# A change to a kernel

A Trainium2 kernel in raw Bass. Each change is traced through the code before it is run; then its result is given, and at the end why.

## The inputs

From the reference program:

~~~python
D_MODEL = 1024
BATCH = 1
SEQ = 512
DEPTH = 1
CHUNK = 64
N_META = 16
Q_BLOCK = 128
ROPE_THETA = 10000.0
EPS = 1e-6
NEG_INF = -1e30
BIG_ID = 2 ** 30
DIFF_HEADS = 4
DIFF_HEAD_DIM = 64
DIFF_V_DIM = 2 * DIFF_HEAD_DIM
DIFF_QK_WIDTH = DIFF_HEADS * 2 * DIFF_HEAD_DIM
DIFF_WIDTH = DIFF_HEADS * DIFF_V_DIM
FOX_HEADS = 8
FOX_HEAD_DIM = 64
FOX_WIDTH = FOX_HEADS * FOX_HEAD_DIM
DQ_OFF = 0
DK_OFF = DQ_OFF + DIFF_QK_WIDTH
DV_OFF = DK_OFF + DIFF_QK_WIDTH
FQ_OFF = DV_OFF + DIFF_WIDTH
FK_OFF = FQ_OFF + FOX_WIDTH
FV_OFF = FK_OFF + FOX_WIDTH
FF_OFF = FV_OFF + FOX_WIDTH
GA_OFF = FF_OFF + FOX_HEADS
GB_OFF = GA_OFF + D_MODEL
IN_COLS = GB_OFF + D_MODEL
PEER_HEADS = 8
PEER_N_KEYS = 128
PEER_N_EXPERTS = PEER_N_KEYS * PEER_N_KEYS
PEER_KEY_DIM = 256
PEER_HALF = PEER_KEY_DIM // 2
PEER_TOPK = 16
PEER_TOKEN_BLOCK = 256
kernel_name = "hybrid_diff_fox_peer_block"
_drawn_inputs = setup_inputs
def setup_inputs(seed: int = 0) -> dict:
    key = jax.random.key(seed)
    ks = jax.random.split(key, 20)
    f32 = jnp.float32
    nrm = lambda k, shape, s: jax.random.normal(k, shape, f32) * s
    gain = lambda k, shape: 1.0 + 0.05 * jax.random.normal(k, shape, f32)
    return {
        "x": jax.random.normal(ks[0], (BATCH, SEQ, D_MODEL), f32),
        "meta_tokens": nrm(ks[1], (N_META, D_MODEL), 1.0),
        "norm_mix_g": gain(ks[2], (DEPTH, D_MODEL)),
        "w_in": nrm(ks[3], (DEPTH, D_MODEL, IN_COLS), D_MODEL ** -0.5),
        "b_gate": nrm(ks[4], (DEPTH, 2 * D_MODEL), 0.02),
        "b_forget": 3.0 + nrm(ks[5], (DEPTH, FOX_HEADS), 0.1),
        "diff_qnorm_g": gain(ks[6], (DEPTH, DIFF_HEAD_DIM)),
        "diff_knorm_g": gain(ks[7], (DEPTH, DIFF_HEAD_DIM)),
        "diff_lambda": nrm(ks[8], (DEPTH, 4, DIFF_HEAD_DIM), 0.1),
        "diff_subln_g": gain(ks[9], (DEPTH, DIFF_V_DIM)),
        "fox_qnorm_g": gain(ks[10], (DEPTH, FOX_HEAD_DIM)),
        "fox_knorm_g": gain(ks[11], (DEPTH, FOX_HEAD_DIM)),
        "w_branch_diff": nrm(ks[12], (DEPTH, DIFF_WIDTH, D_MODEL), DIFF_WIDTH ** -0.5),
        "w_branch_fox": nrm(ks[13], (DEPTH, FOX_WIDTH, D_MODEL), FOX_WIDTH ** -0.5),
        "w_out": nrm(ks[14], (DEPTH, D_MODEL, D_MODEL), D_MODEL ** -0.5),
        "norm_ffn_g": gain(ks[15], (DEPTH, D_MODEL)),
        "peer_w_q": nrm(ks[16], (DEPTH, D_MODEL, PEER_HEADS * PEER_KEY_DIM), D_MODEL ** -0.5),
        "peer_subkeys": nrm(ks[17], (DEPTH, PEER_HEADS, 2, PEER_N_KEYS, PEER_HALF), PEER_HALF ** -0.5),
        "peer_u": nrm(ks[18], (DEPTH, PEER_N_EXPERTS, D_MODEL), D_MODEL ** -0.5),
        "peer_v": nrm(ks[19], (DEPTH, PEER_N_EXPERTS, D_MODEL), 0.5),
    }
def setup_inputs(seed=0):
    import zlib
    import numpy as np
    out = dict(_drawn_inputs(seed))
    spreads = {}
    factors = {'b_gate': 3.981, 'fox_qnorm_g': 2.925, 'fox_knorm_g': 2.909}
    for name, (base, spread) in spreads.items():
        noise = np.random.default_rng([zlib.crc32(name.encode()), seed]).standard_normal(out[name].shape)
        drawn = base * np.exp(spread * noise) if base else spread * noise
        out[name] = __import__('jax').numpy.asarray(drawn.astype(out[name].dtype))
    for name, factor in factors.items():
        out[name] = (out[name] * factor).astype(out[name].dtype)
    return out
~~~

## The kernel

This version passes the check below. Parts that the changes do not touch are left out, as marked.

~~~python
from contextlib import ExitStack
import concourse.bass as bass
from concourse import mybir
ALU = mybir.AluOpType
ACT = mybir.ActivationFunctionType
AX = mybir.AxisListType
F32 = mybir.dt.float32
F32R = mybir.dt.float32r
BF16 = mybir.dt.bfloat16
U32 = mybir.dt.uint32
P = 128
D = 1024
KD = D // P
SEQ = 512
N_META = 16
NT = SEQ // P
KEYS = SEQ + N_META
# ... lines 18 to 21 left out
DH, DV, DPAIRS = 64, 128, 4
N_DIFF, N_FOX = 4, 8
W = 512
DQ, DK, DVO, FQ, FK, FV = (i * W for i in range(6))
FF = 6 * W
GATES = FF + N_FOX
PH, NKEYS, TOPK = 8, 128, 16
SLOTS = PH * TOPK
WSLOTS = 4
WK = 2
GT = 32
GBLK = SEQ // GT
G4 = 4
HOTS = 4
AHEAD = 2
EB = 4
NB = NKEYS // EB
LOWEST = -3.0e38
MASKED = -1.0e30
C_ID, C_TRI, C_MASKD, C_MASKF, C_W = 0, P, 2 * P, 3 * P, 4 * P
K_MIXG, K_FQG, K_FKG, K_SUB, K_ROW0, K_ROW1, K_LSEL, K_LNEG, K_FFNG = 0, 8, 9, 10, 11, 12, 13, 21, 29
K_W = 37
R_QG, R_KG, R_LAM, R_W = 0, DH, 2 * DH, 6 * DH
def build(nc, x, meta, w_in, b_gate, b_forget, w_bd, w_bf, w_out, w_pq, subkeys_t, u_t, v,
          table, cols, rows, rope, gate_map, out):
    with ExitStack() as ctx:
        def sb(name, shape, dt=F32):
# ... lines 49 to 55 stand in the diff
        def carve(names, at=0):
            for name, n in names:
                spans[name] = arena[:, at:at + n]
                at += n
            assert at <= h2T_at
# ... lines 61 to 72 stand in the diff
        at = {}
        end = 0
        for name, n in (("u", EB * D), ("u_hi", EB * D), ("h_hi", KD * SEQ), ("w0", EB * SEQ), ("w_hi0", EB * SEQ),
                        ("w1", EB * SEQ), ("w_hi1", EB * SEQ), ("v0", EB * W), ("v_hi0", EB * W), ("v1", EB * W),
                        ("v_hi1", EB * W), ("g0", EB * SEQ), ("g1", EB * SEQ)):
            at[name] = end
            end += n
        assert end <= h2T_at
        u_whole = over("u_whole", at["u"], [EB, KD, P])
        u_lo = over("u_lo", at["u"], [EB, KD, P], F32R)
        u_hi = over("u_hi", at["u_hi"], [EB, KD, P], F32R)
        h_hi = over("h_hi", at["h_hi"], [KD, SEQ], F32R)
        h_lo = over("h_lo", h2T_at, [KD, SEQ], F32R)
        w_whole = [over(f"w_whole{i}", at[f"w{i}"], [EB, SEQ]) for i in range(2)]
        w_lo = [over(f"w_lo{i}", at[f"w{i}"], [EB, SEQ], F32R) for i in range(2)]
        w_hi = [over(f"w_hi{i}", at[f"w_hi{i}"], [EB, SEQ], F32R) for i in range(2)]
        v_whole = [over(f"v_whole{i}", at[f"v{i}"], [EB, W]) for i in range(2)]
        v_lo = [over(f"v_lo{i}", at[f"v{i}"], [EB, W], F32R) for i in range(2)]
        v_hi = [over(f"v_hi{i}", at[f"v_hi{i}"], [EB, W], F32R) for i in range(2)]
        gates = [over(f"gates{i}", at[f"g{i}"], [GBLK, EB, GT]) for i in range(2)]
        h2T = arena[:, h2T_at:h2T_at + KD * SEQ].rearrange("p (k q) -> p k q", k=KD)
        hs = sb("hs", [P, NT, D])
        ropeC = sb("ropeC", [P, 2, NT + 1, DH])
# ... lines 96 to 112 left out
        nmax = sb("nmax", [P, 16])
# ... lines 114 to 117 left out
        slot = sb("slot", [P, 3, P])
        iota16 = sb("iota16", [P, TOPK])
        iota128 = sb("iota128", [P, NKEYS])
        gsum = sb("gsum", [P, 2, PH])
        v_t = v.rearrange("(b j p) n -> b p j n", j=EB, p=P)
        gate_map_t = gate_map.rearrange("b p (n e) t -> n p b (e t)", e=EB)
        xn = [work[:, 0:D], work[:, D:2 * D]]
        xin = [gbuf[:, i, :, :].rearrange("p e t -> p (e t)")[:, 0:D] for i in range(2)]
        xsq = gbuf[:, 0, :, :].rearrange("p e t -> p (e t)")[:, D:2 * D]
        heads = [work[:, 0:W], work[:, 5120:5120 + W]]
        qT = [work[:, 512:1024].rearrange("p (j q) -> p j q", j=DPAIRS),
              work[:, 1024:1536].rearrange("p (j q) -> p j q", j=DPAIRS)]
        qraw = work[:, 1536:2048]
        qA = work[:, 2048:2560]
        probs = [work[:, 1536 + i * KEYS:1536 + (i + 1) * KEYS] for i in range(4)]
        PT = [work[:, 3648 + i * 640:3648 + (i + 1) * 640] for i in range(2)]
        ya, yb = work[:, 5120:5632], work[:, 5632:6144]
        ysq = work[:, 0:W]
        tg = work[:, 0:2048].rearrange("p (n w) -> p n w", n=4)
        merged = work[:, 2048:3072]
        mT = work[:, 3072:4096].rearrange("p (k q) -> p k q", k=KD)
# ... lines 139 to 165 stand in the diff
        Y = ctx.enter_context(nc.psum_tensor("Y", [P, D], F32))
        def bank(i):
            return SC[:, i * W:(i + 1) * W]
        def part_bank(o):
            return (TR[:, :], OV[:, :], Y[:, 0:W], Y[:, W:2 * W])[o % 4]
        def meta_T(c):
            b = (c % 2) * 2 * W
# ... lines 173 to 176 left out
        w_in_sem = [sem(f"w_landed{i}") for i in range(WSLOTS)]
        chunk_done = sem("chunk_done")
# ... lines 179 to 217 left out
        merged_ready = sem("merged_ready")
        mT_psum = sem("mT_psum")
        mT_ready = sem("mT_ready")
        hs_ready = sem("hs_ready")
# ... lines 222 to 229 stand in the diff
        gate_shift = sem("gate_shift")
        gate_exp = sem("gate_exp")
        route_ready = sem("route_ready")
        slot_psum = sem("slot_psum")
        slot_ready = sem("slot_ready")
# ... lines 235 to 237 left out
        gmap_copied = sem("gmap_copied")
# ... lines 239 to 257 left out
        KV = [DK, FK, DVO, FV]
        tiles = [(s * P, P) for s in range(NT)] + [(SEQ, N_META)]
        NKT = len(tiles)
        PASSES = [(NT, 0), (1, 2, 3)]
# ... lines 262 to 295 stand in the diff
            first_chunk[key] = len(all_chunks)
            all_chunks.extend(v[:, k:k + WK, c0:c0 + W] for k in range(0, k_tiles, WK))
        for k, t, a in order:
            if k == "kv":
                add_group((k, a), w_in, KV[a[1]], KD)
            elif k == "q":
                add_group((k, t, a), w_in, (DQ, FQ)[a], KD)
            elif k == "gate":
                add_group((k, t, a), w_in, GATES + a * W, KD)
            elif k == "branch":
                add_group((k, t, a), (w_bd, w_bf)[a // 2], (a % 2) * W, 4)
            elif k == "out":
                add_group((k, t, a), w_out, a * W, KD)
            elif k == "pq":
                add_group((k, t, a), w_pq, a * W, KD)
        def group_done(k_tiles, *key):
            return first_chunk[key] + k_tiles // WK
        def kv_item(p, g, i):
            return (0 if p == 0 else 4 * len(PASSES[0])) + g * len(PASSES[p]) + i
        def kv_bank(p, g, i):
            return kv_item(p, g, i) % 4
        head_items = []
        for k, t, a in order:
            if k == "kv" and a[1] < 2:
                head_items += [("k", a[0], a[1], i) for i in range(len(PASSES[a[0]]))]
            elif k == "q":
                head_items.append(("q", t, a))
        head_no = {key: n for n, key in enumerate(head_items)}
        V_ITEMS = [0, 2 * len(PASSES[0])]
        def wait_kv(eng, p, g, i):
# ... lines 326 to 328 left out
            else:
                eng.wait_ge(chunk_done, group_done(KD, "kv", (p, g)))
        N_LOADS = 13
        CONSTS = 16 * N_LOADS
        N_GROUPS = SEQ // G4
        token_order = [NT, 0, 1, 2, 3]
        block = ctx.enter_context(nc.Block())
        @block.sync
        def _(sp):
            def load_x(i, t):
                c0, r = tiles[t]
                src = x[c0:c0 + r, :] if t < NT else meta
                sp.dma_start(xin[i % 2][0:r, :], src).then_inc(x_in[i % 2], 16)
            def load_chunk(n):
                if n >= WSLOTS:
                    sp.wait_ge(chunk_done, n - WSLOTS + 1)
                sp.dma_start(wring[:, n % WSLOTS, :, :], all_chunks[n]).then_inc(w_in_sem[n % WSLOTS], 16)
            load_x(0, token_order[0])
            load_x(1, token_order[1])
            consts = [(small[:, :], cols), (ident[:, :], table[:, 0:2 * P]),
                      (work[:, 2048:2048 + 2 * P], table[:, 2 * P:C_W]),
                      (ropeC[:, 0, :, :], rope[:, :, 0:DH]), (ropeS[:, 0, :, :], rope[:, :, DH:2 * DH]),
                      (work[:, 4096:4096 + R_W], rows),
                      (subk[:, :, :], subkeys_t),
                      (wf[:, :, :], w_in[:, FF:FF + N_FOX].rearrange("(k p) n -> p k n", p=P)),
                      (bf[:, :], b_forget)]
            consts += [(bgate[32 * n:32 * n + 1, :], b_gate[:, n * W:(n + 1) * W]) for n in range(4)]
            assert len(consts) == N_LOADS
            for dst, src in consts:
                sp.dma_start(dst, src).then_inc(consts_in, 16)
            for n in range(WSLOTS):
                load_chunk(n)
            for i in range(2, NKT):
                sp.wait_ge(xn_ready, i - 1)
                load_x(i, token_order[i])
            for t in range(NT):
                sp.dma_start(hs[:, t, :], x[t * P:(t + 1) * P, :]).then_inc(res_in, 16)
            for n in range(WSLOTS, len(all_chunks)):
                load_chunk(n)
            def load_u(b, j):
                if not (isinstance(b, int) and b == 0):
                    sp.wait_ge(pre_ready, b * EB + (j + 1 - EB))
                sp.dma_start(u_whole[:, j, :, :], u_t[b * EB + j]).then_inc(u_landed[j], 16)
            def load_v(b, h):
                if not (isinstance(b, int) and b == 0):
                    sp.wait_ge(part_ready, b * (2 * NT) + (NT * (h + 1) - 2 * NT))
                sp.dma_start(v_whole[h], v_t[b][:, :, h * W:(h + 1) * W]).then_inc(v_landed[h], 16)
            def load_g(b, parity):
                if not (isinstance(b, int) and b < 2):
                    sp.wait_ge(w_gated, b * EB - EB)
                sp.dma_start(gates[parity].rearrange("p b j t -> p b (j t)"), gate_map_t[b]).then_inc(g_landed[parity], 16)
# ... lines 380 to 389 left out
            sp.wait_ge(chunk_done, group_done(KD, "gate", NT - 1, 3))
# ... lines 391 to 394 left out
            sp.wait_ge(slot_ready, NT)
            load_v(0, 0)
            for i in range(2):
                sp.wait_ge(gmap_stored[i], 16 * (GBLK // 2))
# ... lines 399 to 409 left out
            for t in range(NT):
                sp.wait_ge(part_added, 2 * NT * NB - NT + t + 1)
                sp.dma_start(out[t * P:(t + 1) * P, :], hs[:, t, :]).then_inc(out_stored, 16)
            sp.wait_ge(out_stored, 16 * NT)
        @block.tensor
        def _(pe):
            idm = ident[:, 0:P]
            tri = ident[:, P:2 * P]
            def use_chunks(key, k_tiles, lhs, acc, bias=None):
                if bias is not None:
                    nc.tensor.matmul(acc, *bias, start=True, stop=False)
                for j in range(k_tiles // WK):
                    n = first_chunk[key] + j
                    pe.wait_ge(w_in_sem[n % WSLOTS], 16 * (n // WSLOTS + 1))
                    for i in range(WK):
                        k = j * WK + i
                        mm = nc.tensor.matmul(acc, lhs(k), wring[:, n % WSLOTS, i, :],
                                              start=(k == 0 and bias is None), stop=(k == k_tiles - 1))
                    mm.then_inc(chunk_done, 1)
            def turn(dst, src, r=P):
                for j in range(src.shape[-1] // P):
                    mm = nc.tensor.transpose(dst[:, j * P:j * P + r], src[0:r, j * P:(j + 1) * P], ident[0:r, 0:r])
                return mm
            def headsT(key, r):
                i = head_no[key]
                pe.wait_ge(heads_ready, i + 1)
                if i >= 1:
                    pe.wait_ge(qk_ready, i)
                turn(TR, heads[i % 2], r).then_inc(headsT_ready, 1)
            def kv(t, a):
                p, g = a
                key_tiles = PASSES[p]
                for j in range(KD // WK):
                    n = first_chunk[("kv", a)] + j
                    pe.wait_ge(w_in_sem[n % WSLOTS], 16 * (n // WSLOTS + 1))
                    for i, s in enumerate(key_tiles):
                        c0, r = tiles[s]
                        m = kv_item(p, g, i)
                        first = kv_item(p, 0, 0)
# ... lines 449 to 454 left out
                        for b in range(WK):
                            k = j * WK + b
                            mm = nc.tensor.matmul(bank(m % 4)[0:r, :], hT[:, k, c0:c0 + r],
                                                  wring[:, n % WSLOTS, b, :], start=(k == 0), stop=(k == KD - 1))
                        if i == len(key_tiles) - 1:
                            mm.then_inc(chunk_done, 1)
                        elif j == KD // WK - 1:
                            mm.then_inc(kv_ready, 1)
# ... lines 463 to 466 left out
            def forget(t, p):
                pe.wait_ge(qk_ready, head_no[("k", p, 1, len(PASSES[p]) - 1)] + 1)
                for s in PASSES[p]:
                    c0, r = tiles[s]
                    o = TR[0:r, s * N_FOX:(s + 1) * N_FOX]
                    nc.tensor.matmul(o, ones[0:1, 0:r], bf[:, :], start=True, stop=False)
                    for k in range(KD):
                        mm = nc.tensor.matmul(o, hT[:, k, c0:c0 + r], wf[:, k, :], start=False, stop=(k == KD - 1))
                mm.then_inc(f_ready, 1)
                pe.wait_ge(logf_ready, p + 1)
                for s in PASSES[p]:
                    r = tiles[s][1]
                    o = TR[0:r, s * N_FOX:(s + 1) * N_FOX]
                    if s == NT:
                        mm = nc.tensor.matmul(o, tri[0:N_META, 0:N_META], logf[0:N_META, NT, :], start=True, stop=True)
                        continue
                    nc.tensor.matmul(o, ones[0:N_META, :], logf[0:N_META, NT, :], start=True, stop=False)
                    for b in range(s):
                        nc.tensor.matmul(o, ones[:, :], logf[:, b, :], start=False, stop=False)
                    mm = nc.tensor.matmul(o, tri, logf[:, s, :], start=False, stop=True)
                mm.then_inc(cum_ready, 1)
                pe.wait_ge(cum_copied, p + 1)
                for i, s in enumerate(PASSES[p]):
                    r = tiles[s][1]
                    mm = nc.tensor.transpose(TR[0:16, i * P:i * P + r], cum2[0:r, s, :], ident[0:r, 0:r])
                mm.then_inc(cumT_ready, 1)
            def q(t, g):
                if g == 0 and t < 2:
                    pe.wait_ge(v_copied, 2 * sum(len(x_) for x_ in PASSES[0:t + 1]))
                use_chunks(("q", t, g), KD, lambda k: hT[:, k, t * P:(t + 1) * P], bank(g))
            def qT_(t, g):
                headsT(("q", t, g), P)
            def scores(t, c):
                n, nk = 16 * t + c, (t + 1) * P
                if c >= 2:
                    pe.wait_ge(exp_ready, n - 1)
# ... lines 503 to 508 left out
                b = (c % 2) * 2 * W
# ... lines 510 to 514 left out
                mm = nc.tensor.matmul(accm, query, kT[lo:lo + DH, int(fox), g // 2, SEQ:KEYS], start=True,
                                      stop=not fox)
                if fox:
                    mm = nc.tensor.matmul(accm, decL[g // 4][:, g % 4, :], decR[:, SEQ:KEYS], start=False, stop=True)
                mm.then_inc(scores_ready, 1)
            def probsT(t, u):
# ... lines 521 to 529 left out
                turn(TR, pr[:, 0:nk])
                nc.tensor.transpose(meta_T(c), pr[:, nk:nk + N_META], idm).then_inc(PT_ready, 1)
            def pv(t, u):
# ... lines 533 to 540 left out
                o = OV[:, h * wv:(h + 1) * wv]
                pt = PT[u % 2]
                for s in range(t + 1):
                    nc.tensor.matmul(o, pt[:, s * P:(s + 1) * P], V[:, int(fox), s, h * wv:(h + 1) * wv],
                                     start=(s == 0), stop=False)
                nc.tensor.matmul(o, pt[0:N_META, SEQ:SEQ + P], V[0:N_META, int(fox), NT, h * wv:(h + 1) * wv],
                                 start=False, stop=True).then_inc(pv_done, 1)
            def unit(t, u):
# ... lines 549 to 556 stand in the diff
                    if u >= 1:
                        pv(t, u - 1)
                    probsT(t, u)
                    return
                if u == N_DIFF:
# ... lines 562 to 568 left out
            def heads_out(t, _):
                pv(t, 11)
            def gate_(t, n):
                use_chunks(("gate", t, n), KD, lambda k: hT[:, k, t * P:(t + 1) * P], bank(n),
                           (ones[32 * n:32 * n + 1, :], bgate[32 * n:32 * n + 1, :]))
            def yT_(t, b):
# ... lines 575 to 579 left out
                turn(TR, (ya, yb)[b]).then_inc(yT_psum, 1)
            def branch(t, n):
# ... lines 582 to 584 left out
                use_chunks(("branch", t, n), 4, lambda k: yT[:, b, k, :], bank(n))
            def merge(t, _):
                pe.wait_ge(merged_ready, 2 * t + 2)
                turn(SC, merged).then_inc(mT_psum, 1)
            def out_(t, n):
                pe.wait_ge(mT_ready, t + 1)
                use_chunks(("out", t, n), KD, lambda k: mT[:, k, :], bank(2 + n))
            def h2T_(t, _):
# ... lines 593 to 618 stand in the diff
                    n = t * (P // G4) + m
                    pe.wait_ge(hot2_ready, n + 1)
                    pe.wait_ge(hot1_ready, n + 1)
                    if n >= 2:
                        pe.wait_ge(gmap_copied, n - 1)
                    for i in range(G4):
                        y0 = (n % 2) * W + i * P
                        mm = nc.tensor.matmul(Y[:, y0:y0 + P], onehot[:, n % HOTS, i, 1, :], onehot[:, n % HOTS, i, 0, :],
                                              start=True, stop=True)
                    mm.then_inc(gmap_psum, 1)
            def dense_u(b, j):
# ... lines 630 to 632 left out
                for k in range(KD):
                    nc.tensor.matmul(bank(j), u_hi[:, j, k, :], h_hi[:, k, :], start=(k == 0), stop=False)
                    nc.tensor.matmul(bank(j), u_hi[:, j, k, :], h_lo[:, k, :], start=False, stop=False)
                    mm = nc.tensor.matmul(bank(j), u_lo[:, j, k, :], h_hi[:, k, :], start=False, stop=(k == KD - 1))
                mm.then_inc(pre_ready, 1)
            def dense_v(b, parity, h):
                pe.wait_ge(w_split, b * EB + EB)
                pe.wait_ge(v_split, b * 2 + (h + 1))
                for o in range(NT):
                    if h or not (isinstance(b, int) and b == 0):
                        pe.wait_ge(part_added, b * (2 * NT) + (NT * h + o + 1 - NT))
                    q = slice(o * P, (o + 1) * P)
                    for j in range(EB):
# ... lines 646 to 649 left out
                        mm = nc.tensor.matmul(part_bank(o), w_lo[parity][:, j, q], v_hi[h][:, j, :], start=False, stop=(j == EB - 1))
                    mm.then_inc(part_ready, 1)
# ... lines 652 to 656 left out
            def dense(t, j):
# ... lines 658 to 662 left out
            for i, s in enumerate(token_order):
# ... lines 664 to 667 left out
                turn(SC[:, (i % 2) * D:(i % 2 + 1) * D], xn[i % 2], r).then_inc(xT_ready, 1)
# ... lines 669 to 676 left out
            pe.wait_ge(gmap_copied, N_GROUPS)
# ... lines 678 to 684 left out
        def _(act):
            steps, roots = [0], [0]
            def after(ins):
                steps[0] += 1
                ins.then_inc(act_step, 1)
                act.wait_ge(act_step, steps[0])
            def squares(dst, src, acc=None):
                nc.scalar.activation(dst, src, ACT.Square, accum_out=acc).then_inc(sq_ready, 1)
# ... lines 693 to 696 left out
            def copy(dst, src, signal):
                nc.scalar.activation(dst, src, ACT.Copy).then_inc(signal, 1)
# ... lines 699 to 703 left out
            def kv(t, a):
                p, g = a
                for i, s in enumerate(PASSES[p]):
# ... lines 707 to 710 left out
                    src = bank(kv_bank(p, g, i))
# ... lines 712 to 730 left out
            def q(t, g):
                act.wait_ge(chunk_done, group_done(KD, "q", t, g))
# ... lines 733 to 742 left out
            def unit(t, u):
# ... lines 744 to 755 left out
                copy(PT[u % 2][:, 0:(t + 1) * P], TR[:, 0:(t + 1) * P], PT_copied)
            def heads_out(t, _):
# ... lines 758 to 760 left out
            def gate_(t, n):
                act.wait_ge(ya_ready, t + 1)
                act.wait_ge(chunk_done, group_done(KD, "gate", t, n))
                nc.scalar.activation(tg[:, n, :], bank(n), ACT.Tanh, scale=0.5).then_inc(tanh_ready, 1)
            def merge(t, _):
                act.wait_ge(mT_psum, t + 1)
                copy(mT.rearrange("p k q -> p (k q)"), SC[:, 0:D], mT_ready)
            def h2_(t, _):
                act.wait_ge(hs_ready, 2 * t + 2)
# ... lines 770 to 783 stand in the diff
                g_ = gate[:, n * 2 * TOPK:(n + 1) * 2 * TOPK]
                nc.scalar.activation(g_, g_, ACT.Exp).then_inc(gate_exp, 1)
            def gmap(t, span):
                for m in range(*span):
                    n = t * (P // G4) + m
                    blk, i = divmod(n, GT // G4)
# ... lines 790 to 792 left out
                    copy(gbuf[:, blk % 2, :, i * G4:(i + 1) * G4].rearrange("p e t -> p t e"),
                         Y[:, (n % 2) * W:(n % 2 + 1) * W].rearrange("p (t e) -> p t e", t=G4), gmap_copied)
                    if i == GT // G4 - 1:
                        act.wait_ge(gmap_copied, n + 1)
                        act.dma_start(gate_map[blk], gbuf[:, blk % 2, :, :]).then_inc(gmap_stored[blk % 2], 16)
            def high(dst, src, signal):
                nc.scalar.activation(dst, src, ACT.Copy).then_inc(signal, 1)
# ... lines 800 to 805 left out
            def gelu(b, parity, j):
                act.wait_ge(pre_ready, b * EB + (j + 1))
                if j == 0 and not (isinstance(b, int) and b < 2):
                    act.wait_ge(part_ready, b * (2 * NT) - 2 * NT)
                nc.scalar.activation(w_whole[parity][:, j, :], bank(j), ACT.Gelu).then_inc(act_ready, 1)
# ... lines 811 to 826 left out
            def dense(t, j):
                if j < 0:
                    act.wait_ge(h2T_ready, NT)
                    act.wait_ge(u_landed[0], 16)
                    high(h_hi, h2T[:, :, :], h_high)
# ... lines 832 to 841 left out
            for i, s in enumerate(token_order):
                r = tiles[s][1]
                act.wait_ge(x_in[i % 2], 16 * (i // 2 + 1))
                if i >= 1:
                    act.wait_ge(xn_ready, i)
# ... lines 847 to 853 stand in the diff
                    work_of[k](t, a)
            for j in range(EB - 1):
                w_high_(0, 0, j)
            dense_block(1, 1)
# ... lines 858 to 866 left out
        def _(dve):
            steps, sums = [0], [0]
            def after(ins):
                steps[0] += 1
                ins.then_inc(dve_step, 1)
                dve.wait_ge(dve_step, steps[0])
# ... lines 873 to 883 left out
            def norm_heads(key, r, psum, which, tile, scale):
# ... lines 885 to 900 left out
                for lo, src in ((0, H), (H, 0)):
                    ins = nc.vector.tensor_tensor(v3(qA[0:r, :])[:, :, lo:lo + H], v3(qraw[0:r, :])[:, :, src:src + H],
# ... lines 903 to 905 left out
            def put_T(key, dst, r, gain):
                dve.wait_ge(headsT_ready, head_no[key] + 1)
                src = TR[:, :].rearrange("p (j q) -> p j q", j=DPAIRS)[:, :, 0:r]
                if gain is None:
                    nc.vector.tensor_copy(dst, src).then_inc(qk_ready, 1)
                else:
                    nc.vector.tensor_scalar(dst, src, gain, None, ALU.mult).then_inc(qk_ready, 1)
# ... lines 913 to 927 left out
            def forget(t, p):
                dve.wait_ge(f_ready, p + 1)
                for s in PASSES[p]:
# ... lines 931 to 934 left out
                    ins = nc.vector.tensor_tensor(cum2[0:r, s, 8:16], logf[0:r, s, :], cum2[0:r, s, 8:16],
# ... lines 936 to 938 left out
                for s in PASSES[p]:
                    r = tiles[s][1]
                    ins = nc.vector.tensor_tensor(logf[0:r, s, :], logf[0:r, s, :], cum2[0:r, s, 0:8], ALU.subtract)
# ... lines 942 to 949 left out
                for i, s in enumerate(PASSES[p]):
                    c0, r = tiles[s]
                    src = TR[0:16, i * P:i * P + r]
# ... lines 953 to 973 left out
            def unit(t, u):
# ... lines 975 to 998 left out
                if u == N_DIFF:
                    dve.wait_ge(pv_done, 12 * t + N_DIFF)
                    nc.vector.tensor_copy(ya, OV[:, :]).then_inc(od_copied, 1)
# ... lines 1002 to 1012 left out
            def yT_(t, b):
# ... lines 1014 to 1018 left out
                else:
                    nc.vector.tensor_copy(dst, TR[:, :]).then_inc(yT_ready, 1)
            def merge(t, _):
                for n in range(2):
                    dve.wait_ge(chunk_done, group_done(4, "branch", t, 2 + n))
# ... lines 1024 to 1029 left out
            def out_(t, n):
                dve.wait_ge(chunk_done, group_done(KD, "out", t, n))
                if n == 0 and t == 0:
                    dve.wait_ge(res_in, 16 * NT)
# ... lines 1034 to 1036 left out
            def h2_(t, _):
                wait_squares()
                inverse_root(P, 1, D)
                nc.vector.tensor_scalar(h2, hs[:, t, :], rstd[:, 0:1], None, ALU.mult).then_inc(h2_ready, 1)
            def h2T_(t, _):
                dve.wait_ge(h2T_psum, t + 1)
                nc.vector.tensor_tensor(h2T[:, :, t * P:(t + 1) * P], SC[:, 0:D].rearrange("p (k q) -> p k q", k=KD),
                                        small[:, K_FFNG:K_FFNG + KD].unsqueeze(2).to_broadcast([P, KD, P]),
                                        ALU.mult).then_inc(h2T_ready, 1)
            def top16(vals, inds, src, n, signal=None, value=None):
                after(nc.vector.max(vals[:, 0:8], src))
                nc.vector.max_index(inds[:, 0:8], vals[:, 0:8], src)
                ins = nc.vector.match_replace(scrap[:, 0:n], vals[:, 0:8], src, LOWEST)
                if signal is not None:
                    ins.then_inc(signal, 1)
                    dve.wait_ge(signal, value)
                else:
                    after(ins)
                after(nc.vector.max(vals[:, 8:16], scrap[:, 0:n]))
                after(nc.vector.max_index(inds[:, 8:16], vals[:, 8:16], scrap[:, 0:n]))
            def keys(t, n):
# ... lines 1058 to 1064 stand in the diff
                hh = slice(2 * n, 2 * n + 2)
                for h in (2 * n, 2 * n + 1):
                    after(nc.vector.tensor_tensor(cand.rearrange("p (a b) -> p a b", a=TOPK),
                                                  top[:, 2 * h, :].unsqueeze(2).to_broadcast([P, TOPK, TOPK]),
                                                  top[:, 2 * h + 1, :].unsqueeze(1).to_broadcast([P, TOPK, TOPK]),
                                                  ALU.add))
                    top16(best[:, h, :], posn[:, h, :], cand, TOPK * TOPK)
                e0 = n * 2 * TOPK
                if t >= 1 and n == 0:
                    dve.wait_ge(slot_psum, t)
                g2 = gate[:, e0:e0 + 2 * TOPK].rearrange("p (h k) -> p h k", h=2)
                nc.vector.tensor_tensor(g2, best[:, hh, :], best[:, hh, 0:1].to_broadcast([P, 2, TOPK]),
                                        ALU.subtract).then_inc(gate_shift, 1)
# ... lines 1078 to 1084 stand in the diff
                    for h in range(2):
                        ins = nc.vector.tensor_tensor(hot[:, h, :, :],
                                                      posf[:, c, h, :].unsqueeze(2).to_broadcast([P, TOPK, TOPK]),
                                                      iota16[:, :].unsqueeze(1).to_broadcast([P, TOPK, TOPK]),
                                                      ALU.is_equal)
                    after(ins)
                    for h in range(2):
                        ins = nc.vector.tensor_tensor(hot[:, h, :, :], hot[:, h, :, :],
                                                      topf[:, 4 * n + 2 * h + c, :].unsqueeze(1)
                                                      .to_broadcast([P, TOPK, TOPK]), ALU.mult)
                    after(ins)
                    after(nc.vector.tensor_reduce(sel[:, c, e0:e0 + 2 * TOPK],
                                                  hot.rearrange("p h k a -> p (h k) a"), AX.X, ALU.add))
                dve.wait_ge(gate_exp, m + 1)
                after(nc.vector.tensor_reduce(gsum[:, 0, hh], g2, AX.X, ALU.add))
                after(nc.vector.reciprocal(gsum[:, 1, hh], gsum[:, 0, hh]))
                nc.vector.tensor_tensor(g2, g2, gsum[:, 1, hh].unsqueeze(2).to_broadcast([P, 2, TOPK]),
                                        ALU.mult).then_inc(route_ready, 1)
            def slots(t, _):
# ... lines 1104 to 1110 stand in the diff
                for m in range(m0, min(m1, P // G4)):
                    n = t * (P // G4) + m
                    if n >= HOTS:
                        dve.wait_ge(gmap_psum, n - HOTS + 1)
                    for i in range(G4):
                        q_ = m * G4 + i
                        ins = nc.vector.tensor_scalar(onehot[:, n % HOTS, i, 0, :], iota128[:, :],
                                                      slot[:, 0, q_:q_ + 1], slot[:, 2, q_:q_ + 1],
# ... lines 1119 to 1137 left out
            def add_parts(b, h):
                for o in range(NT):
                    dve.wait_ge(part_ready, b * (2 * NT) + (NT * h + o + 1))
                    if not (isinstance(b, int) and b == 0):
                        dve.wait_ge(part_added, b * (2 * NT) + (NT * h + o + 1 - 2 * NT))
# ... lines 1143 to 1159 left out
            def dense(t, j):
                if j < 0:
                    dve.wait_ge(h_high, 1)
                    dve.wait_ge(chunk_done, group_done(KD, "pq", NT - 1, 3))
# ... lines 1164 to 1195 left out
            def put_hT(i):
                c0, r = tiles[token_order[i]]
                dve.wait_ge(xT_ready, i + 1)
                src = SC[:, (i % 2) * D:(i % 2 + 1) * D].rearrange("p (k q) -> p k q", k=KD)[:, :, 0:r]
# ... lines 1200 to 1234 left out
        def _(pool):
# ... lines 1236 to 1240 left out
            for t in range(NT):
                pool.wait_ge(slot_ready, t + 1)
                for m in range(P // G4):
                    n = t * (P // G4) + m
                    if n >= HOTS:
                        pool.wait_ge(gmap_psum, n - HOTS + 1)
# ... lines 1247 to 1300 left out
~~~

## The check

Each version is built for the chip and then run in the instruction-level simulator with its race detector on. The run must end, and the outputs must be finite and agree with the reference within bounds. A version can fail by a data race, a semaphore race, a deadlock, NaN or inf, wrong values, a read of memory that it has not written, or a refusal by the build. The simulator fills memory that was never written with NaN and refuses most reads of bytes that still belong to an earlier tile.

## Change 1, to the kernel above

~~~diff
--- before.py
+++ after.py
@@ -49,7 +49,7 @@
             return ctx.enter_context(nc.sbuf_tensor(name, shape, dt))
         def sem(name):
             return ctx.enter_context(nc.semaphore(name))
-        h2T_at, ARENA = 38144, 38144 + KD * SEQ
+        h2T_at, ARENA = 41344, 41344 + KD * SEQ
         arena = sb("arena", [P, ARENA])
         base = nc.sbuf_base - 4 * ARENA
         spans = {}
@@ -61,12 +61,13 @@
         def over(name, at, dims, dt=F32):
             return nc.alloc_sbuf_tensor_at(name, [P, *dims], dt, offset=base + 4 * at)[:]
         carve((("kT", 2 * DPAIRS * KEYS), ("V", 2 * (NT + 1) * W), ("hT", KD * KEYS), ("wring", WSLOTS * WK * W),
-               ("subk", 2 * PH * NKEYS), ("work", 6144), ("onehot", HOTS * G4 * 2 * P), ("gbuf", 2 * NKEYS * GT)))
+               ("subk", 2 * PH * NKEYS), ("work", 6144), ("choice", 3200), ("onehot", HOTS * G4 * 2 * P), ("gbuf", 2 * NKEYS * GT)))
         kT = spans["kT"].rearrange("p (b j k) -> p b j k", b=2, j=DPAIRS)
         V = spans["V"].rearrange("p (b s w) -> p b s w", b=2, s=NT + 1)
         hT = spans["hT"].rearrange("p (k q) -> p k q", k=KD)
         wring = spans["wring"].rearrange("p (s k w) -> p s k w", s=WSLOTS, k=WK)
         subk = spans["subk"].rearrange("p (n k) -> p n k", n=2 * PH)
+        choice = spans["choice"]
         work = spans["work"]
         gbuf = spans["gbuf"].rearrange("p (b e t) -> p b e t", b=2, e=NKEYS)
         onehot = spans["onehot"].rearrange("p (b x c k) -> p b x c k", b=HOTS, x=G4, c=2)
@@ -139,27 +140,26 @@
         yT = work[:, 4096:5120].rearrange("p (b k q) -> p b k q", b=2, k=4)
         hsq = work[:, 5120:6144]
         h2 = work[:, 0:1024]
-        pq = work[:, 1024:2048].rearrange("p (b w) -> p b w", b=2)
-        pqT = work[:, 2048:2560].rearrange("p (j q) -> p j q", j=4)
-        scrap = work[:, 2560:2816]
-        cand = work[:, 2816:3072]
-        hot = work[:, 3072:3584].rearrange("p (h k a) -> p h k a", h=2, k=TOPK)
+        pqT = choice[:, 0:1024].rearrange("p (b j q) -> p b j q", b=2, j=4)
+        scrap = choice[:, 1024:1280]
+        cand = choice[:, 1280:1536]
+        hot = choice[:, 1536:2048].rearrange("p (h k a) -> p h k a", h=2, k=TOPK)
         decL = [work[0:16, 0:W].rearrange("p (h q) -> p h q", h=4),
                 work[0:16, 5632:5632 + W].rearrange("p (h q) -> p h q", h=4)]
         def routing(at, dt, *dims):
             n = 1
             for d in dims:
                 n *= d
-            v = work[:, at:at + n] if dt is F32 else work[:, at:at + n].bitcast(dt)
+            v = choice[:, at:at + n] if dt is F32 else choice[:, at:at + n].bitcast(dt)
             names = "abc"[:len(dims)]
             return v.rearrange(f"p ({' '.join(names)}) -> p {' '.join(names)}", **dict(zip(names, dims)))
-        top = routing(5120, F32, 2 * PH, TOPK)
-        topi = routing(5376, U32, 2 * PH, TOPK)
-        topf = routing(5632, F32, 2 * PH, TOPK)
-        best = routing(5888, F32, PH, TOPK)
-        posn = routing(6016, U32, PH, TOPK)
-        posa = routing(3584, U32, 2, 2, TOPK)
-        posf = routing(3648, F32, 2, 2, TOPK)
+        top = routing(2176, F32, 2 * PH, TOPK)
+        topi = routing(2432, U32, 2 * PH, TOPK)
+        topf = routing(2688, F32, 2 * PH, TOPK)
+        best = routing(2944, F32, PH, TOPK)
+        posn = routing(3072, U32, PH, TOPK)
+        posa = routing(2048, U32, 2, 2, TOPK)
+        posf = routing(2112, F32, 2, 2, TOPK)
         SC = ctx.enter_context(nc.psum_tensor("SC", [P, 4 * W], F32))
         TR = ctx.enter_context(nc.psum_tensor("TR", [P, W], F32))
         OV = ctx.enter_context(nc.psum_tensor("OV", [P, W], F32))
@@ -222,8 +222,6 @@
         h2_ready = sem("h2_ready")
         h2T_psum = sem("h2T_psum")
         h2T_ready = sem("h2T_ready")
-        pq_copied = sem("pq_copied")
-        pqT_psum = sem("pqT_psum")
         pqT_copied = sem("pqT_copied")
         key_scores = sem("key_scores")
         keys_taken = sem("keys_taken")
@@ -262,34 +260,37 @@
         KV = [DK, FK, DVO, FV]
         front = ([("q", 0), ("q", 1), ("qT", 0), ("qT", 1)] + [("unit", u) for u in range(12)] + [("heads_out", 0)]
                  + [("gate", n) for n in range(4)] + [("yT", 0), ("yT", 1)]
-                 + [("branch", n) for n in range(4)] + [("merge", 0), ("out", 0), ("out", 1), ("h2", 0), ("h2T", 0)]
-                 + [p for n in range(4) for p in (("pq", n), ("keys", n), ("route", n))])
+                 + [("branch", n) for n in range(4)] + [("merge", 0), ("out", 0), ("out", 1), ("h2", 0), ("h2T", 0)])
+        choose = [("pq", 0)]
+        for n in range(4):
+            choose += ([("pq", n + 1)] if n < 3 else []) + [("keys", n), ("route", n)]
         cost = {"kv": 20, "kT": 4, "forget": 8, "q": 8, "qT": 3, "unit": 5, "heads_out": 5, "gate": 7, "yT": 2,
-                "branch": 4, "merge": 5, "out": 7, "h2": 4, "h2T": 3, "pq": 7, "keys": 9, "route": 8, "dense": 5}
+                "branch": 4, "merge": 5, "out": 7, "h2": 4, "h2T": 3, "pq": 7, "keys": 9, "route": 8, "dense": 5,
+                "slots": 2, "gmap": 1.5}
         def kv_pieces(p):
             return [("kv", (p, 0)), ("kT", (p, 0)), ("kv", (p, 1)), ("kT", (p, 1)), ("kv", (p, 2)), ("kv", (p, 3)),
                     ("forget", p)]
-        def gates_and_front(t):
-            pieces = []
+        def choice_and_front(t):
+            groups = P // G4
+            side = [(k, t, a) for k, a in choose] + [("slots", t, 0)]
             if t + 1 < NT:
-                pieces = (kv_pieces(1) if t == 0 else []) + front
+                side += [("gmap", t, (m, m + 1)) for m in range(groups)]
+                pieces = [(k, t + 1, a) for k, a in (kv_pieces(1) if t == 0 else []) + front]
             else:
-                pieces = [("dense", j) for j in range(-1, EB)]
-            groups = P // G4
-            total, done, e, order = sum(cost[k] for k, _ in pieces), 0, 0, [("slots", t, 0)]
-            for k, a in pieces:
-                done += cost[k]
-                order.append((k, t + 1, a))
-                e1 = groups * done // total
-                if e1 > e:
-                    order.append(("gmap", t, (e, e1)))
-                    e = e1
-            if e < groups:
-                order.append(("gmap", t, (e, groups)))
-            return order
+                order, side = side, [("gmap", t, (m, m + 1)) for m in range(groups)]
+                pieces = [("dense", t, j) for j in range(-1, EB)]
+            spread = sum(cost[k] for k, _, _ in side) / sum(cost[k] for k, _, _ in pieces)
+            order, due = ([] if t + 1 < NT else order), 0
+            for piece in pieces:
+                order.append(piece)
+                due += spread * cost[piece[0]]
+                while side and due >= cost[side[0][0]] / 2:
+                    due -= cost[side[0][0]]
+                    order.append(side.pop(0))
+            return order + side
         order = [(k, 0, a) for k, a in kv_pieces(0) + front]
         for t in range(NT):
-            order += gates_and_front(t)
+            order += choice_and_front(t)
         all_chunks, first_chunk = [], {}
         def add_group(key, w, c0, k_tiles):
             v = w.rearrange("(k p) n -> p k n", p=P)
@@ -549,8 +550,6 @@
                 if u == 0:
                     pe.wait_ge(qk_ready, head_no[("q", t, 1)] + 1)
                     pe.wait_ge(dec_ready, t + 1 + (2 if t else 1))
-                    if t >= 1:
-                        pe.wait_ge(keys_taken, 4 * t)
                 if u < N_DIFF:
                     scores(t, 2 * u)
                     scores(t, 2 * u + 1)
@@ -593,26 +592,33 @@
                 pe.wait_ge(h2_ready, t + 1)
                 turn(SC, h2).then_inc(h2T_psum, 1)
             def pq_(t, n):
+                m = 4 * t + n
                 pe.wait_ge(h2T_ready, t + 1)
-                if n >= 2:
-                    pe.wait_ge(pq_copied, 4 * t + n - 1)
-                use_chunks(("pq", t, n), KD, lambda k: h2T[:, k, t * P:(t + 1) * P], bank(2 + n % 2))
+                if n >= 1:
+                    pe.wait_ge(pqT_copied, m)
+                elif t >= 1:
+                    pe.wait_ge(gmap_copied, t * (P // G4))
+                for i in range(KD // WK):
+                    c = first_chunk["pq", t, n] + i
+                    pe.wait_ge(w_in_sem[c % WSLOTS], 16 * (c // WSLOTS + 1))
+                    for k in range(i * WK, (i + 1) * WK):
+                        for j in range(4):
+                            mm = nc.tensor.matmul(Y[:, j * P:(j + 1) * P], wring[:, c % WSLOTS, k % WK, j * P:(j + 1) * P],
+                                                  h2T[:, k, t * P:(t + 1) * P], start=(k == 0), stop=(k == KD - 1))
+                    mm.then_inc(chunk_done, 1)
             def keys(t, n):
                 m = 4 * t + n
-                pe.wait_ge(pq_copied, m + 1)
-                turn(TR, pq[:, n % 2, :]).then_inc(pqT_psum, 1)
                 pe.wait_ge(pqT_copied, m + 1)
                 if m >= 1:
                     pe.wait_ge(keys_taken, m)
                 for j in range(4):
-                    mm = nc.tensor.matmul(OV[:, j * P:(j + 1) * P], pqT[:, j, :], subk[:, 4 * n + j, :],
+                    mm = nc.tensor.matmul(Y[:, W + j * P:W + (j + 1) * P], pqT[:, n % 2, j, :], subk[:, 4 * n + j, :],
                                           start=True, stop=True)
                 mm.then_inc(key_scores, 1)
             def slots(t, _):
                 pe.wait_ge(route_ready, 4 * t + 4)
-                pe.wait_ge(pqT_copied, 4 * t + 4)
                 for c, src in enumerate((sel[:, 0, :], sel[:, 1, :], gate[:, :])):
-                    mm = nc.tensor.transpose(TR[:, c * P:(c + 1) * P], src, idm)
+                    mm = nc.tensor.transpose(Y[:, c * P:(c + 1) * P], src, idm)
                 mm.then_inc(slot_psum, 1)
             def gmap(t, span):
                 for m in range(*span):
@@ -770,14 +776,11 @@
                 squares(hsq, hs[:, t, :], ss[:, 0:1])
                 root(P, 1)
             def pq_(t, n):
+                m = 4 * t + n
                 act.wait_ge(chunk_done, group_done(KD, "pq", t, n))
-                copy(pq[:, n % 2, :], bank(2 + n % 2), pq_copied)
-            def keys(t, n):
-                m = 4 * t + n
-                act.wait_ge(pqT_psum, m + 1)
-                if m >= 1:
-                    act.wait_ge(key_scores, m)
-                copy(pqT.rearrange("p j q -> p (j q)"), TR[:, :], pqT_copied)
+                if m >= 2:
+                    act.wait_ge(key_scores, m - 1)
+                copy(pqT[:, n % 2, :, :].rearrange("p j q -> p (j q)"), Y[:, 0:W], pqT_copied)
             def route(t, n):
                 m = 4 * t + n
                 act.wait_ge(gate_shift, m + 1)
@@ -847,7 +850,7 @@
                 squares(xsq[0:r, :], xin[i % 2][0:r, :], ss[0:r, 0:1])
                 root(r, 1)
             work_of = {"kv": kv, "kT": kT_, "forget": forget, "q": q, "unit": unit, "heads_out": heads_out, "gate": gate_,
-                       "merge": merge, "h2": h2_, "pq": pq_, "keys": keys, "route": route,
+                       "merge": merge, "h2": h2_, "pq": pq_, "route": route,
                        "gmap": gmap, "dense": dense}
             for k, t, a in order:
                 if k in work_of:
@@ -1058,7 +1061,7 @@
                 m = 4 * t + n
                 dve.wait_ge(key_scores, m + 1)
                 for j in range(4):
-                    top16(top[:, 4 * n + j, :], topi[:, 4 * n + j, :], OV[:, j * P:(j + 1) * P], NKEYS,
+                    top16(top[:, 4 * n + j, :], topi[:, 4 * n + j, :], Y[:, W + j * P:W + (j + 1) * P], NKEYS,
                           keys_taken if j == 3 else None, m + 1)
             def route(t, n):
                 m = 4 * t + n
@@ -1078,7 +1081,7 @@
                 nc.vector.tensor_copy(topf[:, 4 * n:4 * n + 4, :], topi[:, 4 * n:4 * n + 4, :])
                 nc.vector.tensor_scalar(posa[:, 0, :, :], posn[:, hh, :], 4, None, ALU.logical_shift_right)
                 after(nc.vector.tensor_scalar(posa[:, 1, :, :], posn[:, hh, :], TOPK - 1, None, ALU.bitwise_and))
-                after(nc.vector.tensor_copy(work[:, 3648:3712], work[:, 3584:3648].bitcast(U32)))
+                after(nc.vector.tensor_copy(choice[:, 2112:2176], choice[:, 2048:2112].bitcast(U32)))
                 if m == 0:
                     dve.wait_ge(iota_ready, 2)
                 for c in range(2):
@@ -1104,7 +1107,7 @@
                 dve.wait_ge(slot_psum, t + 1)
                 if t:
                     dve.wait_ge(hot2_ready, t * (P // G4))
-                nc.vector.tensor_copy(slot[:, :, :].rearrange("p c q -> p (c q)"), TR[:, 0:3 * P]).then_inc(slot_ready, 1)
+                nc.vector.tensor_copy(slot[:, :, :].rearrange("p c q -> p (c q)"), Y[:, 0:3 * P]).then_inc(slot_ready, 1)
                 dve.wait_ge(slot_ready, t + 1)
             def gmap(t, span):
                 m0, m1 = (m + AHEAD if m else 0 for m in span)
~~~

### Trace

1. Hunks in order.
- `h2T_at` goes from 38144 to 41344 and ARENA to 45440 words.
- `carve` gains "choice", 3200 words, between work and onehot.
- `pq` is removed. `pqT` becomes two buffers in choice. scrap, cand, hot, top, topi, topf, best, posn, posa and posf move to choice.
- Semaphores `pq_copied` and `pqT_psum` go.
- `order` is rebuilt: pq/keys/route/slots/gmap of tile t are mixed into the front of t+1, and for t = 3 the gmaps are mixed into dense.
- PE `unit` loses the wait on `keys_taken`.
- PE `pq_` writes the transposed product straight into Y[:, 0:512]. `keys` writes Y[:, 512:1024]. `slots` writes Y[:, 0:384].
- ACT `pq_` copies Y bank 0 to pqT, and ACT `keys` is removed, also from `work_of`.
- DVE `keys` and `slots` read Y. The posf copy goes through choice.

2. Carve arithmetic. kT 4224, V 5120 (9344), hT 4224 (13568), wring 4096 (17664), subk 2048 (19712), work 6144 (25856), choice 3200 (29056), onehot 4096 (33152), gbuf 8192 (41344). This equals `h2T_at`, so the assert holds. Inside choice: pqT 0..1024, scrap to 1280, cand to 1536, hot to 2048, posa to 2112, posf to 2176, top to 2432, topi to 2688, topf to 2944, best to 3072, posn to 3200. Nothing overlaps, and the posf copy's 2112:2176 and 2048:2112 match.

3. Space. The arena is 181760 bytes. hs adds 16384, ropeC and ropeS 5120, slot 1536, iota128 512, iota16 and gsum 128, which gives 205440. Of the roughly 212992 usable bytes, 7552 remain. small 148, ident 1024, bgate 2048, wf 256, bf 32, nmax 64, and likely ones 512, sel 1024, gate 512, logf 160 and cum2 320 bring it to about 211540. decR and a copy of the masks are declared in lines left out. A full-width fp32 decR of 2112 bytes would pass the limit. The total cannot be formed, so a refusal for space stays open.

4. Is the direct product the right transpose? lhsT is wring[:, slot, k%2, 128 columns] and rhs is h2T[:, k, tile]. The output has query dims on partitions and tokens along the free axis, which is what `pqT[:, n % 2, j, :]` must be as lhsT in `keys`. Both operands are fp32 in SBUF, and each output is 128 fp32 columns. Shapes and meaning agree.

5. What do the start flags do? The loops are `for i`, `for k`, then `for j in range(4)`, with `start=(k == 0)` and all four outputs in Y[:, 0:512], one 2 KiB bank, all four quadrants.
- k=0, j=0: start clears the bank's bits, writes columns 0..127 and sets their bits.
- k=0, j=1: start clears the bits of the whole bank again, those of columns 0..127 included, then writes 128..255.
- k=0, j=2 and j=3 do the same. After k=0 the data of all four blocks is there, but only columns 384..511 have their bits set.
- k=1, j=0: no start and the bits are clear, so it overwrites. The k=0 product is lost and the bits become set. j=1 and j=2 behave the same; j=3 adds.
- k=2, a middle trip: all four add. k=7, the last: all four add.
The Trainium skill's PSUM page states this for groups open at once in one bank and quadrant: the second start clears the first group's bits, the next matmul overwrites, and no error is raised.

6. Is the loss closed elsewhere? No matmul repeats k=0, and every (t, n) runs the same loop. `forget` and `pv` put several groups in one bank, but each runs its whole contraction before the next start. `kv` interleaves groups, but in `bank(m % 4)`, separate banks. So in all 16 pq groups, blocks j=0,1,2 sum only k=1..7, dropping 128 of 1024 input features.

7. How far does it reach? Blocks j=0,1 are the two halves of one head, and j=2,3 those of the next. Every head has at least one damaged half. About an eighth of the query variance is missing, so key scores move by roughly a third of their spread, and the top-16 sets and the gates change. The selected experts change for most tokens, and v with scale 0.5 feeds the output. The values stay finite.

8. Ordering of Y bank 0. pq(t,n>=1) waits `pqT_copied >= m`, so the last copy is out. pq(t,0) for t>=1 waits `gmap_copied >= 32t`, and all gmaps of t-1 precede it because `order + side` drains. `slots` lost its `pqT_copied` wait, yet `keys(t,3)` on PE already waited for 4t+4. The first gmap of t waits `hot2_ready` and `hot1_ready`, which follow DVE's copy of slot out of Y and its `slot_ready` wait. Ordered.

9. Bank 1 and pqT. `keys` m waits `keys_taken >= m`. gmap n=32t+1 writes bank 1 only after one-hots that DVE builds after its top16 reads. ACT's pqT copy m waits `key_scores >= m-1`, so keys m-2 has finished with that half. The PE order pq0, pq1, keys0, route0, pq2 lets m=2 wait for value 1, already issued. No cycle appears.

10. Dropped `keys_taken` wait in `unit`: OV is no longer written by keys, and TR no longer by keys or slots, so that wait has nothing left to guard there. In the front code printed nothing touches Y.

11. Dense overlays end at 32768. v1 at 24576..26624 and g0 at 28672 now meet choice and onehot. Their loads sit in lines left out; g0 and g1 appear to follow `gmap_stored`, which is after every one-hot. Nothing printed contradicts it.

12. Weighing. The synchronisation printed holds up. The certain fault is step 5: four accumulation groups interleaved over k in one PSUM bank, each start wiping the others' written bits. It acts on every schedule and, on a chip, yields finite, wrong queries. A space refusal is possible but unproven. Forecast: the kernel runs to its end and the outputs disagree with the reference.

Verdict before the run: it gives wrong values (chance of passing: 4 in 100).

### Result

The version was refused by the build.

~~~text
AssertionError: ran out of SBUF while allocating tensor nmax (dt.float32[128, 16]); need 64B, have 0B (base=229344, top=229344)
  line 1301, in kernel: build(nc, **aps, out=out)
  line 114, in build: nmax = sb("nmax", [P, 16])
  line 49, in sb: return ctx.enter_context(nc.sbuf_tensor(name, shape, dt))
~~~

## Trying a fix

The build asked 64B for `nmax` and had 0B: base and top are both 229344. The added `("choice", 3200)` raised `ARENA` by 3200 words, 12800 bytes per partition. After `nmax`, `slot`, `iota16`, `iota128` and `gsum` need 2176 bytes, besides lines left out.

A repair must free more than `nmax`. `hot` can reuse `scrap` and `cand`, dead by then on the vector engine: 512 words. A three-deep `onehot` ring still exceeds `AHEAD`: 1024 words.

Two faults hide behind the refusal. Step 5's `start` must fire once per bank. Also, `q(t+1,0)` or the next `kv` now precedes `pq_`, whose `h2T_ready` wait kept banks 0 and 1 of `SC` from being overwritten while `h2T_` reads them. Waiting in the tensor engine's `h2T_` covers both successors.

~~~diff
--- before.py
+++ after.py
@@ -33,5 +33,5 @@
 GBLK = SEQ // GT
 G4 = 4
-HOTS = 4
+HOTS = 3
 AHEAD = 2
 EB = 4
@@ -50,5 +50,5 @@
         def sem(name):
             return ctx.enter_context(nc.semaphore(name))
-        h2T_at, ARENA = 41344, 41344 + KD * SEQ
+        h2T_at, ARENA = 39808, 39808 + KD * SEQ
         arena = sb("arena", [P, ARENA])
         base = nc.sbuf_base - 4 * ARENA
@@ -62,5 +62,5 @@
             return nc.alloc_sbuf_tensor_at(name, [P, *dims], dt, offset=base + 4 * at)[:]
         carve((("kT", 2 * DPAIRS * KEYS), ("V", 2 * (NT + 1) * W), ("hT", KD * KEYS), ("wring", WSLOTS * WK * W),
-               ("subk", 2 * PH * NKEYS), ("work", 6144), ("choice", 3200), ("onehot", HOTS * G4 * 2 * P), ("gbuf", 2 * NKEYS * GT)))
+               ("subk", 2 * PH * NKEYS), ("work", 6144), ("choice", 2688), ("onehot", HOTS * G4 * 2 * P), ("gbuf", 2 * NKEYS * GT)))
         kT = spans["kT"].rearrange("p (b j k) -> p b j k", b=2, j=DPAIRS)
         V = spans["V"].rearrange("p (b s w) -> p b s w", b=2, s=NT + 1)
@@ -144,5 +144,5 @@
         scrap = choice[:, 1024:1280]
         cand = choice[:, 1280:1536]
-        hot = choice[:, 1536:2048].rearrange("p (h k a) -> p h k a", h=2, k=TOPK)
+        hot = choice[:, 1024:1536].rearrange("p (h k a) -> p h k a", h=2, k=TOPK)
         decL = [work[0:16, 0:W].rearrange("p (h q) -> p h q", h=4),
                 work[0:16, 5632:5632 + W].rearrange("p (h q) -> p h q", h=4)]
@@ -154,11 +154,11 @@
             names = "abc"[:len(dims)]
             return v.rearrange(f"p ({' '.join(names)}) -> p {' '.join(names)}", **dict(zip(names, dims)))
-        top = routing(2176, F32, 2 * PH, TOPK)
-        topi = routing(2432, U32, 2 * PH, TOPK)
-        topf = routing(2688, F32, 2 * PH, TOPK)
-        best = routing(2944, F32, PH, TOPK)
-        posn = routing(3072, U32, PH, TOPK)
-        posa = routing(2048, U32, 2, 2, TOPK)
-        posf = routing(2112, F32, 2, 2, TOPK)
+        top = routing(1664, F32, 2 * PH, TOPK)
+        topi = routing(1920, U32, 2 * PH, TOPK)
+        topf = routing(2176, F32, 2 * PH, TOPK)
+        best = routing(2432, F32, PH, TOPK)
+        posn = routing(2560, U32, PH, TOPK)
+        posa = routing(1536, U32, 2, 2, TOPK)
+        posf = routing(1600, F32, 2, 2, TOPK)
         SC = ctx.enter_context(nc.psum_tensor("SC", [P, 4 * W], F32))
         TR = ctx.enter_context(nc.psum_tensor("TR", [P, W], F32))
@@ -592,4 +592,5 @@
                 pe.wait_ge(h2_ready, t + 1)
                 turn(SC, h2).then_inc(h2T_psum, 1)
+                pe.wait_ge(h2T_ready, t + 1)
             def pq_(t, n):
                 m = 4 * t + n
@@ -605,5 +606,6 @@
                         for j in range(4):
                             mm = nc.tensor.matmul(Y[:, j * P:(j + 1) * P], wring[:, c % WSLOTS, k % WK, j * P:(j + 1) * P],
-                                                  h2T[:, k, t * P:(t + 1) * P], start=(k == 0), stop=(k == KD - 1))
+                                                  h2T[:, k, t * P:(t + 1) * P], start=(k == 0 and j == 0),
+                                                  stop=(k == KD - 1))
                     mm.then_inc(chunk_done, 1)
             def keys(t, n):
@@ -1082,5 +1084,5 @@
                 nc.vector.tensor_scalar(posa[:, 0, :, :], posn[:, hh, :], 4, None, ALU.logical_shift_right)
                 after(nc.vector.tensor_scalar(posa[:, 1, :, :], posn[:, hh, :], TOPK - 1, None, ALU.bitwise_and))
-                after(nc.vector.tensor_copy(choice[:, 2112:2176], choice[:, 2048:2112].bitcast(U32)))
+                after(nc.vector.tensor_copy(choice[:, 1600:1664], choice[:, 1536:1600].bitcast(U32)))
                 if m == 0:
                     dve.wait_ge(iota_ready, 2)
~~~

The arena shrinks by 1536 words, 6144 bytes, and the carve again ends exactly at `h2T_at`, 39808. The five printed tensors from `nmax` on need 2240 bytes; the left-out ones likely fit in the other 3904. One `start` per bank lets blocks 1 to 3 overwrite on clear bits, then add. The ring of three waits only on groups issued earlier. Remaining risks are the unseen allocations and waits in left-out lines; a pass is more likely than not. Chance of passing: 69 in 100.

The patched version stopped with an error in the simulator.

~~~text
RuntimeError: I-1424: start=False matmul into Y outside an open accumulation group in that PSUM bank (none started, already stopped, or the data belongs to another group): missing start=True?
~~~

### A second try, on top of the first

The run shows the refusal for space gone: the kernel built and ran up to I-1424. The first patch fell short in curing step 5.

With `start=(k == 0 and j == 0)` only block 0 opens a group. The matmul at k=0, j=1 goes to columns 128 to 255 of `Y` with `start=False`. But block 0 has its `stop` at k=7, j=0, before the `start=False` matmuls of blocks 1 to 3 at k=7: that is likely the "already stopped" case of the message, and the simulator refuses it.

Each block can instead have its own `start`, after the previous block's contraction ends, as in `forget` and `pv`. So here `j` becomes the outer loop. It needs KD // WK = 4 chunks at once, and `WSLOTS` is 4. Each chunk is released in the last block only.

~~~diff
--- before.py
+++ after.py
@@ -600,13 +600,13 @@
                 elif t >= 1:
                     pe.wait_ge(gmap_copied, t * (P // G4))
-                for i in range(KD // WK):
-                    c = first_chunk["pq", t, n] + i
-                    pe.wait_ge(w_in_sem[c % WSLOTS], 16 * (c // WSLOTS + 1))
-                    for k in range(i * WK, (i + 1) * WK):
-                        for j in range(4):
-                            mm = nc.tensor.matmul(Y[:, j * P:(j + 1) * P], wring[:, c % WSLOTS, k % WK, j * P:(j + 1) * P],
-                                                  h2T[:, k, t * P:(t + 1) * P], start=(k == 0 and j == 0),
-                                                  stop=(k == KD - 1))
-                    mm.then_inc(chunk_done, 1)
+                for j in range(4):
+                    for k in range(KD):
+                        c = first_chunk["pq", t, n] + k // WK
+                        if j == 0 and k % WK == 0:
+                            pe.wait_ge(w_in_sem[c % WSLOTS], 16 * (c // WSLOTS + 1))
+                        mm = nc.tensor.matmul(Y[:, j * P:(j + 1) * P], wring[:, c % WSLOTS, k % WK, j * P:(j + 1) * P],
+                                              h2T[:, k, t * P:(t + 1) * P], start=(k == 0), stop=(k == KD - 1))
+                        if j == 3 and k % WK == WK - 1:
+                            mm.then_inc(chunk_done, 1)
             def keys(t, n):
                 m = 4 * t + n
~~~

Each block now opens, accumulates eight matmuls and stops before the next `start`, which clears only bits and leaves finished data. The loader can fill all four slots, since the chunks they held belong to earlier groups, so no wait is circular. `chunk_done` still rises by four per group, in chunk order. What remains is a possible race in the interleaved order through left-out lines, for instance at the dense loads; a pass is likelier than not. Chance of passing: 70 in 100.

The patched version passed the check.

The run confirms that the combined patch passes; it was not run on a chip. It cures the refusal. No run tested the `h2T_ready` wait alone; for `kv` it rests on left-out lines, and for `q` of tiles 2 and 3 a wait in `q` would also serve. "must fire once per bank" is too strict: by the Trainium skill's PSUM page one `start` per bank and quadrant suits the interleaved loops on a chip, but the simulator refused the first patch's loops, where block 0 stops before the last matmuls of the others, and in the loops that passed each block has its own `start`. The error lists three cases and picks none. One `onehot` slot and the earlier release of `wring` slots are given up.

## Why change 1 failed

The rule comes from the allocator's message: allocations may not pass its top. Before the change the routing tensors shared `work`, so the arena had 42240 words instead of 45440 and the later tensors fitted. `work` kept its 6144 words, so nothing was given back.

The second run adds the simulator's rule, as it holds for the matmuls of this kernel: one without `start` must fall inside an accumulation group still open in its PSUM bank. Running each block's contraction to its end satisfies it.

On a chip. The build refuses this version, so no program exists and nothing reaches a chip.

The trace in hindsight. Step 3 went wrong by leaving the sum open. It reached 211540 against 212992, then set `decR` aside as a possibility. `decR[:, SEQ:KEYS]` shows rows of 528 words, 2112 bytes. The carve and the printed slices of `work` leave no place where a tensor kept across tiles could lie. With it the sum is 213652, past the limit that the step itself used. Step 12 still ranked the refusal below wrong values.

The fault of step 5, four groups interleaved in one bank, is real in the printed loops, but the build stopped before it and those loops were not run. The patched version runs one group at a time.

Step 10 asked only about OV, TR and Y and missed SC. In the new order, for t of 1 and 2, only `gmap` pieces of tile t-1 stand between `h2T` of tile t and `("q", t+1, 0)`, and their printed waits do not cover DVE's read of `SC` in `h2T_`. For t+1 = 2 and 3, the only printed wait of `q` before it writes `bank(0)` is on `w_in_sem`, which does not cover that read, so DVE may still read `SC[:, 0:D]`. Formerly `pq_` stood between them with its `h2T_ready` wait. So "The synchronisation printed holds up" in step 12 is false. No run showed this race; the patched version closes it with a wait in the tensor engine's `h2T_`.

To carry over. When a change adds a span to an almost full SBUF arena, add every tensor whose width its slices reveal, and treat a sum that crosses the limit as the first failure. When pieces are reordered, check which PSUM waits the moved piece used to supply to its successors. Where several groups share one bank and quadrant, finish each contraction before the next `start` there.
